# A change to a kernel

A Trainium2 kernel in raw Bass. Each change is traced through the code before it is run; then its result is given, and at the end why.

## The inputs

From the reference program:

~~~python
D_MODEL = 1024
BATCH = 1
SEQ = 512
DEPTH = 2
N_EVEN = (DEPTH + 1) // 2
N_ODD = DEPTH // 2
RMS_EPS = 1e-6
ROPE_THETA = 10000.0
Q_BLOCK = 128
GRID_W = 64
D_FF = 2816
A_HEADS = 4
A_DH = 64
A_QK = A_HEADS * 2 * A_DH
A_V = A_HEADS * 2 * A_DH
B_HEADS = 8
B_DH = 64
B_W = B_HEADS * B_DH
NA_ROWS = 8
NA_COLS = 16
C_WIDTH = 512
C_BLOCKS = 8
C_BW = C_WIDTH // C_BLOCKS
CONV_W = 4
RG_C = 8.0
D_HEADS = 8
D_NOPE = 64
D_ROPE = 32
D_VDIM = 64
D_Q_RANK = 256
D_KV_RANK = 128
EVEN_IN = 2 * A_QK + A_V + 3 * B_W
EVEN_MIX = A_V + B_W
ODD_IN = 2 * C_WIDTH + D_Q_RANK + D_KV_RANK + D_ROPE
ODD_MIX = C_WIDTH + D_HEADS * D_VDIM
kernel_name = "hybrid_diff_na_rglru_mla_encoder"
~~~

The reference program's inputs, by name, type and shape:

~~~text
x: float32 [1, 512, 1024]
ffn1_norm: float32 [2, 1024]
ffn1_wg: float32 [2, 1024, 2816]
ffn1_wu: float32 [2, 1024, 2816]
ffn1_wd: float32 [2, 2816, 1024]
mix_norm: float32 [2, 1024]
ffn2_norm: float32 [2, 1024]
ffn2_wg: float32 [2, 1024, 2816]
ffn2_wu: float32 [2, 1024, 2816]
ffn2_wd: float32 [2, 2816, 1024]
final_norm: float32 [1024]
ev_w_in: float32 [1, 1024, 3072]
ev_w_out: float32 [1, 1024, 1024]
diff_lam: float32 [1, 4, 64]
diff_subln: float32 [1, 128]
na_rpb: float32 [1, 8, 15, 31]
od_w_in: float32 [1, 1024, 1440]
od_w_out: float32 [1, 1024, 1024]
conv_w: float32 [1, 4, 512]
conv_b: float32 [1, 512]
rg_wa: float32 [1, 2, 8, 64, 64]
rg_ba: float32 [1, 2, 512]
rg_wx: float32 [1, 2, 8, 64, 64]
rg_bx: float32 [1, 2, 512]
rg_lam: float32 [1, 2, 512]
mla_gq: float32 [1, 256]
mla_gkv: float32 [1, 128]
mla_wuq: float32 [1, 256, 768]
mla_wukv: float32 [1, 128, 1024]
~~~

## The kernel

This version passes the check below. Parts that the changes do not touch are left out, as marked.

~~~python
from contextlib import ExitStack
import numpy as np
import concourse.bass as bass
from concourse import mybir
ACT = mybir.ActivationFunctionType
ALU = mybir.AluOpType
AX = mybir.AxisListType.X
F32 = mybir.dt.float32
F32R = mybir.dt.float32r
P = 128
SEQ, D, FF = 512, 1024, 2816
KD = D // P
TT = SEQ // P
NF = FF // P
PAIRS = NF // 2
UNIT = 2048
# ... lines 17 to 29 left out
NS = 3
WARM = 14
RP = PAIRS - NS
HALF = SEQ // 2
S1, S2, S3, S4 = range(4)
A11, A12, A21, A22 = range(4, 8)
B11, B21, B22 = range(4, 7)
STEPS = ((0, A11, B11), (0, A12, B21), (0, S2, S2), (0, S3, S3), (0, S1, S1), (0, S4, B22), (1, A11, B11),
         (0, A22, S4), (1, S2, S2), (1, A12, B21), (1, S1, S1), (1, S3, S3), (1, S4, B22), (1, A22, S4))
N_STEP = len(STEPS)
def build_trunk(nc, xT, units, gains, consts, colvec, lamvec, rpb, ident_d, perm_d, rope_a, rope_d, masks_d, last_gain, out):
    ctx = ExitStack()
    with ctx:
        def sem(name):
            return ctx.enter_context(nc.semaphore(name))
        def sb(name, shape, dt=F32, stack=ctx):
            return stack.enter_context(nc.sbuf_tensor(name, shape, dt))
        x = sb("x", [P, KD, SEQ])
        xg_mem = ExitStack()
        xgh = sb("xgh", [P, KD, SEQ], F32R, xg_mem)
        xgl = sb("xgl", [P, KD, SEQ], F32R, xg_mem)
        xg_mem.close()
        xg32 = sb("xg32", [P, 2 * KD, SEQ])
        raw = sb("raw", [P, 2, UNIT])
        wh = sb("wh", [P, 2, UNIT], F32R)
        wl = sb("wl", [P, 2, UNIT], F32R)
# ... lines 56 to 59 left out
        ones = sb("ones", [P, P])
        ident = sb("ident", [P, P])
        gain = sb("gain", [P, 7 * KD])
# ... lines 63 to 68 stand in the diff
        tmh_mem = sb("tmh", [P, 4 * 4 * HALF + 64], F32R, ffn_mem)
        tml_mem = sb("tml", [P, 4 * 4 * HALF + 64], F32R, ffn_mem)
        tmh, tml = (m[:, 0:16 * HALF].rearrange("p (t k n) -> p t k n", t=4, k=4) for m in (tmh_mem, tml_mem))
# ... lines 72 to 74 left out
        mc = sb("mc", [P, 2, 3, HALF], F32, ffn_mem)
# ... lines 76 to 83 left out
        ws = sb("ws", [P, 4, SEQ], F32, sum_mem)
        sum_mem.close()
        ash = sb("ash", [P, 2, SEQ], F32R, ffn_mem)
        asl = sb("asl", [P, 2, SEQ], F32R, ffn_mem)
# ... lines 88 to 176 left out
        ps = ctx.enter_context(nc.psum_tensor("ps", [P, 8, 512], F32))
        C_EPS, C_NLAM, C_KR = 0, 1, 2
        C_RN = 4
        C_NMX, C_SUM, C_CF = 12, 16, 24
        C_OSQ, C_REC = 88, 104
# ... lines 182 to 185 left out
        V_CW, V_CB, V_BA, V_BX, V_LAM, V_GQ, V_GKV, V_SUB = 0, 16, 20, 28, 36, 44, 46, 47
# ... lines 187 to 194 left out
        raw_in = [sem("raw_in0"), sem("raw_in1")]
        w_hi = sem("w_hi")
        w_lo = sem("w_lo")
        w_hi_part = sem("w_hi_part")
        w_lo_part = sem("w_lo_part")
        w_half = sem("w_half")
        x_new = sem("x_new")
# ... lines 202 to 213 left out
        s_sum = sem("s_sum")
        s_hi = sem("s_hi")
        s_lo = sem("s_lo")
# ... lines 217 to 222 stand in the diff
        y_done = sem("y_done")
        xt_done = sem("xt_done")
        xt_read = sem("xt_read")
# ... lines 226 to 231 left out
        def split_hi(act, c, p=0, n=UNIT):
            act.wait_ge(raw_in[c % 2], 16 * p + 16 * (c // 2 + 1))
            if c >= 2:
                act.wait_ge(w_half, 4 * p + 2 * (c - 1))
            nc.scalar.activation(wh[:, c % 2, 0:n], raw[:, c % 2, 0:n], ACT.Copy).then_inc(w_hi, 1)
        def split_lo(dve, c, p=0, n=UNIT):
            dve.wait_ge(w_hi, 2 * p + c + 1)
            nc.vector.tensor_tensor(wl[:, c % 2, 0:n], raw[:, c % 2, 0:n], wh[:, c % 2, 0:n].bitcast(F32),
                                    ALU.subtract).then_inc(w_lo, 1)
        def strip(buf, q):
            return buf.rearrange("p (m c) -> p m c", m=2)[:, :, q * 256:(q + 1) * 256]
        def start_act(act):
# ... lines 244 to 246 left out
            for q in range(4):
# ... lines 248 to 252 left out
                for b in (2 * q, 2 * q + 1):
                    nc.scalar.activation(xgh[:, b, :], x[:, b, :], ACT.Copy,
                                         scale=gain[:, b:b + 1]).then_inc(xg_hi, 1)
# ... lines 256 to 286 left out
        def split_lo_part(pool, c, q, nth):
# ... lines 288 to 292 left out
            ins = nc.gpsimd.tensor_tensor(wl[:, c % 2, quarter(q)], raw[:, c % 2, quarter(q)],
# ... lines 294 to 298 left out
        def three(dst, lh, ll, rh, rl, first, last, onto=False):
            nc.tensor.matmul(dst, lh, rh, start=first, stop=False, skip_group_check=onto)
            nc.tensor.matmul(dst, lh, rl, start=False, stop=False, skip_group_check=onto)
            return nc.tensor.matmul(dst, ll, rh, start=False, stop=last, skip_group_check=onto)
        def block_T(pe, dst, c, m, width=P, step=256, nt=KD, m_step=P):
# ... lines 304 to 309 left out
        def block_T2(pe, dsts, c, wait_x, step=256, m_step=P):
            s = c % 2
            for k in range(KD):
                if wait_x == 0 and k % 2 == 0:
                    if k < KD - 2:
                        pe.wait_ge(w_lo_part, k // 2 + 1)
                    else:
                        pe.wait_ge(w_lo, 1)
                if wait_x is not None:
                    pe.wait_ge(xg_lo, wait_x + k + 1)
                for m in range(2):
                    o = k * step + m * m_step
                    mm = three(dsts[m], wh[:, s, o:o + P], wl[:, s, o:o + P],
                               xgh[:, k, :], xgl[:, k, :], k == 0, k == KD - 1)
                    if k == KD - 1:
# ... lines 325 to 332 stand in the diff
                    dve.wait_ge(y_done, 7 * (n - 1) + b + 1)
                else:
# ... lines 335 to 341 stand in the diff
                    lo_x(dve, n, b)
        def lo_x(dve, n, b):
# ... lines 344 to 351 stand in the diff
                    act.wait_ge(x_new, 8 * (n - 1) + b + 1)
                else:
                    act.wait_ge(x_in[b // 2], 16)
                if n < 6 and b < held:
                    if b >= 6 and last_unit is not None:
                        act.wait_ge(w_half, 2 * (last_unit + 1))
                    nc.scalar.activation(xgh[:, b, :], x[:, b, :], ACT.Copy,
                                         scale=gain[:, n * KD + b:n * KD + b + 1]).then_inc(xg_hi, 1)
                if b == 0 and n:
                    act.wait_ge(ssum_done, n)
                if b == 1 and n:
                    act.wait_ge(sq_sum, 7 * n)
                if b >= 3:
                    act.wait_ge(sq_sum, 7 * n + b - 2)
                dst = acc[:, :] if b == 0 else sqt[:, b % 2, :]
                nc.scalar.activation(dst, x[:, b, :], ACT.Square).then_inc(sq_done, 1)
            for b in range(held, KD):
                act.wait_ge(w_half, 2 * (last_unit + 1))
                nc.scalar.activation(xgh[:, b, :], x[:, b, :], ACT.Copy,
                                     scale=gain[:, n * KD + b:n * KD + b + 1]).then_inc(xg_hi, 1)
# ... lines 372 to 391 left out
        def ffn_up_pe(pe, f, B, n, p):
# ... lines 393 to 405 left out
            if p:
                pe.wait_ge(a32_done, 22 * f + 2 * p)
            if p < NS - 1:
                for m in range(2):
                    block_T(pe, ps[:, 2 + m, :], c1, m, step=P, m_step=1024).then_inc(w_half, 1)
# ... lines 411 to 414 left out
        def slot(buf, B, j):
            q = j % 7
            half = B % 2 if q < 4 else 1 - B % 2
            return buf[:, half, (q % 4) * 512:(q % 4 + 1) * 512]
        def operand(B, j):
            x_, a, _ = STEPS[j]
            return ws[:, a, :] if a < A11 else raw[:, (B + x_) % 2, (a - A11) * 512:(a - A11 + 1) * 512]
# ... lines 422 to 427 left out
        def right_tiles(i):
            if i:
                return (b21h[:, :, :], b21l[:, :, :]) if i == 1 else (b22h[:, :, :], b22l[:, :, :])
# ... lines 431 to 450 stand in the diff
                pe.wait_ge(s_comb, combs - 4)
            if first and j == 0:
                pe.wait_ge(tg_done, 2 * NS * (f + 1))
            if first and j == 3:
                pe.wait_ge(a32_done, 22 * f + 2 * NS)
            if a == S2:
                pe.wait_ge(s_copy, copies + 1)
            if a == S1:
                pe.wait_ge(s_copy, copies + 2)
            if a == A22:
                pe.wait_ge(s_comb, combs + 2)
            bank = 4 * x_ + {A11: 0, S2: 0, S1: 0, A12: 1, S3: 2, A22: 2, S4: 3}[a]
            lh, ll = slot(wh, B, j), slot(wl, B, j)
# ... lines 464 to 466 left out
            mm.then_inc(*((w_half, 2) if j in (10, 13) else (s_prod, 1)))
# ... lines 468 to 470 left out
        def left_hi(act, f, B, r, j):
            x_, a, _ = STEPS[j]
            first = isinstance(r, int) and r == 0
# ... lines 474 to 476 left out
            elif not first:
                prod_wait(act, f, B, r - 1, j + 7)
# ... lines 479 to 485 stand in the diff
            ins.then_inc(w_hi if a == A22 else s_hi, 1)
        def left_lo(dve, f, B, r, j):
            x_, a, _ = STEPS[j]
            first = isinstance(r, int) and r == 0
            if a == A22:
                dve.wait_ge(w_hi, B + 2 * NS + 2 * r + x_ + 1)
            else:
                dve.wait_ge(s_hi, left_count(f, r, j) - (1 if first and j < 4 else 0))
            ins = nc.vector.tensor_tensor(slot(wl, B, j), operand(B, j), slot(wh, B, j).bitcast(F32), ALU.subtract)
            ins.then_inc(w_lo if a == A22 else s_lo, 1)
        def left_sum(dve, f, B, r, x_, i):
            first = isinstance(r, int) and r == 0
# ... lines 498 to 501 left out
            if i == 0:
                dve.wait_ge(raw_in[c % 2], 16 * r + 16 * (c // 2 + 1))
            if x_:
                dve.wait_ge(s_lo, left_count(f, r, (4, 2, 3, 5)[i]) - (1 if first and i in (1, 2) else 0))
# ... lines 506 to 512 stand in the diff
            prod_wait(act, f, B, r, j)
# ... lines 514 to 520 stand in the diff
            j = ((1, 4, 5, 7), (9, 11, 12, 13))[x_][i]
# ... lines 522 to 528 stand in the diff
                dst = tg[:, m, cols]
            else:
# ... lines 531 to 537 stand in the diff
        def prods_act(act, f, B, r, r_next, c_down=None):
            for j in range(N_STEP):
                if j in (0, 2, 4, 6, 8, 10):
                    copy_act(act, f, B, r, j)
                if j == 10 and r_next is None:
                    split_hi(act, c_down)
                if j == 6:
# ... lines 545 to 551 stand in the diff
                elif r_next is not None:
                    left_hi(act, f, B, r_next, j + 6 - N_STEP)
        def prods_dve(dve, f, B, r, r_next, c_down=None):
            for j in range(N_STEP):
# ... lines 556 to 562 left out
                if 8 <= j < 12 and r_next is not None:
                    left_sum(dve, f, B, r_next, 0, j - 8)
                if j + 5 < N_STEP:
# ... lines 566 to 578 stand in the diff
                else:
                    dve.wait_ge(s_sum, done + 2 * i - 3)
                nc.vector.tensor_tensor(tm32[:, dst], u, v, ALU.subtract).then_inc(s_sum, 1)
        def right_part(i):
# ... lines 583 to 592 stand in the diff
                act.wait_ge(xg_free, f + 1)
# ... lines 594 to 600 stand in the diff
            return (ash[:, k2, :], asl[:, k2, :]) if i % 2 == 0 else (tah[:, k2, :], tal[:, k2, :])
        def a_tile(i, k2, j=0):
            return a32[:, bass.ds(2 * i + 4 * j + k2, 1), :]
        def a_hi_act(act, f, i, j=0):
            for k2 in range(2):
                act.wait_ge(a32_done, 22 * f + 2 * i + 4 * j + k2 + 1)
                if i == 0 and k2 == 0 and isinstance(j, int):
                    act.wait_ge(s_lo, left_count(f, RP - 1, 12))
# ... lines 609 to 625 stand in the diff
                mm.then_inc(w_half, 1)
        def down_last_pe(pe, c, src):
            s = c % 2
            pe.wait_ge(w_lo, c + 1)
            for b in range(KD):
                for k2 in range(2):
                    o = k2 * D + b * P
                    mm = three(ps[:, b, :], wh[:, s, o:o + P], wl[:, s, o:o + P], *src(k2), False, k2 == 1)
                if b < KD - 1:
# ... lines 635 to 640 stand in the diff
            h, b = n // 4, n % 4 * 2
            tile = xg32[:, 0:KD, :].rearrange("p (j a) s -> p j (a s)", j=TT)
            return tile[:, 2 * h:2 * h + 2, b * P:(b + 2) * P]
# ... lines 644 to 649 left out
        def final_turn_pe(pe, n, f):
            h, b = n // 4, n % 4 * 2 + f
            pe.wait_ge(x_new, 8 * 5 + 8 * h + b + 1)
# ... lines 653 to 658 left out
        def final_pe(pe, c, src):
            s = c % 2
            pe.wait_ge(w_lo, c + 1)
# ... lines 662 to 704 left out
        def final_act(act):
            act.wait_ge(ssum_done, 6)
            act.wait_ge(w_half, 2 * U_FFN[3] + 4 * NS)
            act.dma_start(gain_row, last_gain.partition_broadcast(P)).then_inc(gain_in, 16)
            nc.scalar.activation(mc[:, 0, 0, 0:1], ones[:, 0:1], ACT.Sqrt)
            for h in range(2):
                for b in range(KD):
                    act.wait_ge(x_new, 8 * 5 + 8 * h + b + 1)
                    if h == 0 and b == 1:
                        act.wait_ge(sq_sum, 7 * 6)
                    if b >= 3:
                        act.wait_ge(sq_sum, 7 * 6 + 7 * h + b - 2)
                    dst = acc[:, tokens(h)] if b == 0 else sqt[:, b % 2, tokens(h)]
                    nc.scalar.activation(dst, x[:, b, tokens(h)], ACT.Square).then_inc(sq_done, 1)
                    if h and b == 3:
                        act.wait_ge(fnorm, 1)
                        nc.scalar.activation(col(C_OSQ, 2), ps[:, 0, 0:2], ACT.Sqrt, bias=col(C_EPS),
                                             scale=1.0 / D).then_inc(fnorm, 1)
                    if h and b == 4:
                        act.wait_ge(fnorm, 3)
                        final_scale_act(act, 0, 0, D).then_inc(out_a, 1)
                    if h and b >= 6:
                        ins = final_scale_act(act, 1, (b - 6) * SEQ, SEQ)
                        if b == 7:
                            ins.then_inc(out_a, 1)
            act.wait_ge(fnorm, 4)
            nc.scalar.activation(col(C_OSQ + 2, 2), ps[:, 4:6, 0:1].rearrange("p a o -> p (a o)"), ACT.Sqrt,
                                 bias=col(C_EPS), scale=1.0 / D).then_inc(fnorm, 1)
            act.wait_ge(fnorm, 6)
            final_scale_act(act, 3, 0, D).then_inc(out_a, 1)
# ... lines 735 to 738 left out
        def final_dve(dve, last_unit):
            for h in range(2):
                for b in range(KD):
                    if h == 0 or b < KD - 1:
                        dve.wait_ge(y_done, 7 * 6 - 7 + 8 * h + b + 1)
                    else:
                        dve.wait_ge(w_half, 2 * (last_unit + 1))
                    nc.vector.scalar_tensor_tensor(x[:, b, tokens(h)], ps[:, b, tokens(h)], 0.5, x[:, b, tokens(h)],
                                                   ALU.mult, ALU.add).then_inc(x_new, 1)
                    if h and b == 1:
                        dve.wait_ge(gain_in, 32)
                    if h and b:
                        final_read_dve(dve, b - 1)
                    if h and b == 3:
                        dve.wait_ge(fnorm, 2)
                        nc.vector.reciprocal(col(C_REC, 2), col(C_OSQ, 2)).then_inc(fnorm, 1)
            final_read_dve(dve, 7)
            dve.wait_ge(fnorm, 5)
            nc.vector.reciprocal(col(C_REC + 2, 2), col(C_OSQ + 2, 2)).then_inc(fnorm, 1)
            dve.wait_ge(fnorm, 6)
            dve.wait_ge(xt_read, 8)
            nc.vector.tensor_scalar(o_tile(2), o_tile(2), col(C_REC + 2), None, ALU.mult).then_inc(out_v, 1)
        def final_pool(pool):
            for h in range(2):
                for b in range(1, KD if h == 0 else KD - 1):
# ... lines 764 to 766 left out
                    nc.gpsimd.tensor_tensor(acc[:, tokens(h)], acc[:, tokens(h)], sqt[:, b % 2, tokens(h)],
                                            ALU.add).then_inc(sq_sum, 1)
        def ffn_pe(pe, f, B, n, last=False):
            for p in range(NS):
                ffn_up_pe(pe, f, B, n, p)
            prods_pe(pe, f, B, 0)
# ... lines 773 to 788 stand in the diff
                    split_hi(act, B + 2 * p + 1)
                if p == 0:
                    norm_act(act, n, 4)
# ... lines 792 to 808 left out
            with act.Fori(1, RP - 1) as r:
                prods_act(act, f, B, r, r + 1)
            c = B + 2 * PAIRS
# ... lines 812 to 827 stand in the diff
                                               rB[:, :], ALU.mult, ALU.mult).then_inc(xn_done, 1)
            if B:
                split_lo(dve, B + 1)
            norm_dve(dve, n)
            dve.wait_ge(rstd, n + 1)
            for p in range(NS):
                for m in range(2):
                    dve.wait_ge(w_half, 2 * (B + 2 * p) + m + 1)
                    if p:
                        dve.wait_ge(a32_done, 22 * f + 2 * p - 1 + m)
# ... lines 838 to 856 left out
                for m in range(2):
                    dve.wait_ge(w_half, 2 * (B + 2 * p + 1) + m + 1)
                    dve.wait_ge(s2_done, 2 * NS * f + 2 * p + m + 1)
                    nc.vector.tensor_tensor(a32[:, 2 * p + m, :], ps[:, 2 + m, :], sg[:, m, :],
                                            ALU.mult).then_inc(a32_done, 1)
# ... lines 862 to 869 left out
            with dve.Fori(1, RP - 1) as r:
                prods_dve(dve, f, B, r, r + 1)
# ... lines 872 to 887 stand in the diff
                pool.wait_ge(silu_done, 22 * f + m + 1)
                nc.gpsimd.tensor_tensor(sg[:, m % 2, :], sg[:, m % 2, :], rB[:, :], ALU.mult).then_inc(s2_done, 1)
# ... lines 890 to 2292 left out
        def _(dve):
# ... lines 2294 to 2305 left out
def unit_rows(w):
    n, d = w.shape
    return w.reshape(n // 256, 2, P, d).transpose(0, 2, 1, 3).reshape(-1, 2 * d)
def unit_quarters(w):
    return w.reshape(2, 4, P, 2, 512).transpose(0, 3, 2, 1, 4).reshape(-1, UNIT)
def padded(a):
    return np.concatenate([a, np.zeros((a.shape[0], UNIT - a.shape[1]), a.dtype)], axis=1)
# ... lines 2313 to 2321 stand in the diff
    inv = (1.0 / (np.float32(10000.0) ** (np.arange(0, dim, 2, dtype=np.float32) / np.float32(dim)))).astype(np.float32)
    ang = (inv[:, None] * np.arange(SEQ, dtype=np.float32)[None, :]).astype(np.float32)
    reps = 2 * (rows - first) // dim
# ... lines 2325 to 2342 left out
def kernel(**inputs):
# ... lines 2344 to 2347 left out
    parts = []
# ... lines 2349 to 2360 left out
    uq = np.concatenate([uq[:, :, 0:64].reshape(2 * P, 512), uq[:, [1, 3, 0, 2, 5, 7, 4, 6], 64:96].reshape(2 * P, 256)],
                        axis=1)
    uq = uq.reshape(2, P, 768).transpose(1, 0, 2).reshape(P, 1536)
    ukv = i["mla_wukv"][0].reshape(P, 8, 2, 64).transpose(0, 2, 1, 3).reshape(P, 1024)
# ... lines 2365 to 2371 stand in the diff
             i["ffn2_norm"][1], i["final_norm"]]
    taps = np.concatenate([channels(i["conv_w"][0, j]) for j in range(4)], axis=1)
    colvec = np.concatenate([taps, channels(i["conv_b"][0]), channels(i["rg_ba"][0].reshape(-1)),
# ... lines 2375 to 2396 left out
~~~

## The check

Each version is built for the chip and then run in the instruction-level simulator with its race detector on. The run must end, and the outputs must be finite and agree with the reference within bounds. A version can fail by a data race, a semaphore race, a deadlock, NaN or inf, wrong values, a read of memory that it has not written, or a refusal by the build. The simulator fills memory that was never written with NaN and refuses most reads of bytes that still belong to an earlier tile.

## Change 1, to the kernel above

~~~diff
--- before.py
+++ after.py
@@ -63,6 +63,9 @@
         cvec = sb("cvec", [P, 48])
         small = sb("small", [P, 136])
         sb("phase", [P, 16])
+        ring_mem = ExitStack()
+        ring = sb("ring", [P, 8, SEQ], F32R, ring_mem)
+        ring_mem.close()
         ffn_mem = ExitStack()
         a32 = sb("a32", [P, NF, SEQ], F32, ffn_mem)
         sb("tm_phase", [P, 48], F32, ffn_mem)
@@ -217,6 +220,7 @@
         s_prod = sem("s_prod")
         s_copy = sem("s_copy")
         s_comb = sem("s_comb")
+        x_part = sem("x_part")
         a32_done = sem("a32_done")
         a_hi = sem("a_hi")
         a_lo = sem("a_lo")
@@ -325,8 +329,8 @@
                         mm.then_inc(w_half, 1)
                 if wait_x is None and k == KD // 2 - 1:
                     mm.then_inc(xg_free, 1)
-        def finish_dve(dve, n, scale, last_unit, held=KD, split=None):
-            for b in range(KD):
+        def finish_dve(dve, n, scale, last_unit, held=KD, split=None, b0=0):
+            for b in range(b0, KD):
                 if b == KD // 2 and split is not None:
                     split_lo(dve, split)
                 if b < KD - 1:
@@ -335,7 +339,7 @@
                     dve.wait_ge(w_half, 2 * (last_unit + 1))
                 nc.vector.scalar_tensor_tensor(x[:, b, :], ps[:, b, :], scale, x[:, b, :],
                                                ALU.mult, ALU.add).then_inc(x_new, 1)
-                if b >= 1 and n < 6 and b <= held:
+                if b > b0 and n < 6 and b <= held:
                     lo_x(dve, n, b - 1)
             for b in range(held, KD) if held < KD else (KD - 1,):
                 if n < 6:
@@ -344,8 +348,8 @@
             dve.wait_ge(xg_hi, 8 * n + b + 1)
             nc.vector.scalar_tensor_tensor(xgl[:, b, :], x[:, b, :], gain[:, n * KD + b:n * KD + b + 1],
                                            xgh[:, b, :].bitcast(F32), ALU.mult, ALU.subtract).then_inc(xg_lo, 1)
-        def finish_act(act, n, last_unit=None, held=KD, split=None):
-            for b in range(KD):
+        def finish_act(act, n, last_unit=None, held=KD, split=None, blocks=range(KD)):
+            for b in blocks:
                 if b == KD // 2 and split is not None:
                     split_hi(act, split)
                 if n:
@@ -431,20 +435,20 @@
             return tuple(m[:, :, :].rearrange("p k s -> p (k s)")[:, 48:48 + 4 * HALF].rearrange("p (k n) -> p k n", k=4)
                          for m in (xgh, xgl))
         def left_count(f, r, j):
-            return (7 + 12 * RP) * f + 7 + 12 * r + j + 1 - (j >= 7)
+            return (38 + 12 * RP) * f + 7 + 12 * r + j + 1 - (j >= 7)
         def prod_wait(eng, f, B, r, j):
             if j in (10, 13):
                 eng.wait_ge(w_half, 2 * (B + 2 * NS + 2 * r) + (2 if j == 10 else 4))
             else:
-                eng.wait_ge(s_prod, 12 * RP * f + 12 * r + j + 1 - (j > 10))
+                eng.wait_ge(s_prod, (24 + 12 * RP) * f + 12 * r + j + 1 - (j > 10))
         def prod_pe(pe, f, B, r, j):
             x_, a, b = STEPS[j]
             first = isinstance(r, int) and r == 0
-            copies, combs = 6 * RP * f + 6 * r + 3 * x_, 8 * RP * f + 8 * r + 4 * x_
+            copies, combs = (12 + 6 * RP) * f + 6 * r + 3 * x_, (28 + 8 * RP) * f + 8 * r + 4 * x_
             if a == A22:
                 pe.wait_ge(w_lo, B + 2 * NS + 2 * r + x_ + 1)
             elif first and j < 2:
-                pe.wait_ge(s_lo, (7 + 12 * RP) * f + 11)
+                pe.wait_ge(s_lo, (38 + 12 * RP) * f + 11)
             else:
                 pe.wait_ge(s_lo, left_count(f, r, j))
             if a == A11 and not first:
@@ -479,7 +483,7 @@
             else:
                 act.wait_ge(w_half, 2 * (B + 2 * NS - (1 if j < 4 else 0)))
             if a < A11:
-                act.wait_ge(s_sum, (4 + 8 * RP) * f + 4 + 8 * r + 4 * x_ + a + 1)
+                act.wait_ge(s_sum, (24 + 8 * RP) * f + 4 + 8 * r + 4 * x_ + a + 1)
             else:
                 act.wait_ge(raw_in[c % 2], 16 * r + 16 * (c // 2 + 1))
             ins = nc.scalar.activation(slot(wh, B, j), operand(B, j), ACT.Copy)
@@ -506,7 +510,7 @@
             elif not first:
                 dve.wait_ge(s_lo, left_count(f, r - 1, (10, 8, 11, 12)[i]))
             if i in (1, 3):
-                dve.wait_ge(s_sum, (4 + 8 * RP) * f + 4 + 8 * r + 4 * x_ + i)
+                dve.wait_ge(s_sum, (24 + 8 * RP) * f + 4 + 8 * r + 4 * x_ + i)
             nc.vector.tensor_tensor(ws[:, i, :], u, v, op).then_inc(s_sum, 1)
         def copy_act(act, f, B, r, j):
             x_, a, _ = STEPS[j]
@@ -514,7 +518,7 @@
             nc.scalar.activation(mc[:, x_, (A11, S2, S1).index(a), :], ps[:, 4 * x_, 0:HALF],
                                  ACT.Copy).then_inc(s_copy, 1)
         def silu_act(act, f, r, m):
-            act.wait_ge(s_comb, 8 * RP * f + 8 * r + 3 + m)
+            act.wait_ge(s_comb, (28 + 8 * RP) * f + 8 * r + 3 + m)
             act.wait_ge(a32_done, 22 * f + 2 * NS + 2 * r - 1 + m)
             nc.scalar.activation(sg[:, m, :], tg[:, m, :], ACT.Silu).then_inc(silu_done, 1)
         def comb_dve(dve, f, B, r, x_, i):
@@ -522,7 +526,7 @@
             m, cols = ((0, slice(0, HALF)), (1, slice(HALF, SEQ)), (0, slice(HALF, SEQ)), (1, slice(0, HALF)))[i]
             bank, part = ((1, 0), (2, 2), (3, 2), (2, 1))[i]
             prod_wait(dve, f, B, r, j)
-            dve.wait_ge(s_copy, 6 * RP * f + 6 * r + 3 * x_ + (1, 3, 3, 3)[i])
+            dve.wait_ge(s_copy, (12 + 6 * RP) * f + 6 * r + 3 * x_ + (1, 3, 3, 3)[i])
             if x_ == 0:
                 if i == 0:
                     dve.wait_ge(silu_done, 22 * f + 2 * NS + 2 * r)
@@ -531,7 +535,7 @@
                 dst = a32[:, bass.ds(2 * NS + 2 * r + m, 1), cols]
             nc.vector.tensor_tensor(dst, ps[:, 4 * x_ + bank, 0:HALF], mc[:, x_, part, :], ALU.add).then_inc(s_comb, 1)
         def a_dve(dve, f, r, m):
-            dve.wait_ge(s_comb, 8 * RP * f + 8 * r + 7 + m)
+            dve.wait_ge(s_comb, (28 + 8 * RP) * f + 8 * r + 7 + m)
             dve.wait_ge(silu_done, 22 * f + 2 * NS + 2 * r + m + 1)
             a = a32[:, bass.ds(2 * NS + 2 * r + m, 1), :]
             nc.vector.tensor_tensor(a, a, sg[:, m, :], ALU.mult).then_inc(a32_done, 1)
@@ -545,7 +549,9 @@
                     silu_act(act, f, r, 0)
                 if j == 8:
                     silu_act(act, f, r, 1)
-                    if r_next is None:
+                    if r_next is None and f < 3:
+                        two_hi(act, f, c_down, 0)
+                    elif r_next is None:
                         a_hi_act(act, f, 0)
                 if j + 6 < N_STEP:
                     left_hi(act, f, B, r, j + 6)
@@ -566,13 +572,15 @@
                     left_lo(dve, f, B, r, j + 5)
                 elif r_next is not None:
                     left_lo(dve, f, B, r_next, j + 5 - N_STEP)
-                if j == 9 and r_next is None:
+                if j == 9 and r_next is None and f < 3:
+                    two_lo(dve, f, 0)
+                elif j == 9 and r_next is None:
                     a_lo_dve(dve, f, 0)
                 if j == 11 and r_next is None:
                     split_lo(dve, c_down)
         def right_sums(dve, f):
             b = [xn[:, 4 * (i // 2):4 * (i // 2) + 4, HALF * (i % 2):HALF * (i % 2 + 1)] for i in range(4)]
-            done = (4 + 8 * RP) * f
+            done = (24 + 8 * RP) * f
             for i, (dst, u, v) in enumerate(((0, b[1], b[0]), (2, b[3], b[1]), (1, b[3], tm32[:, 0]), (3, b[2], tm32[:, 1]))):
                 if i < 2:
                     dve.wait_ge(xn_done, 8 * f + 4 * (i + 1))
@@ -583,10 +591,10 @@
             rows, cols = ((slice(0, 4), slice(0, HALF)), (slice(4, 8), slice(0, HALF)), (slice(4, 8), slice(HALF, SEQ)))[i]
             return *right_tiles(i), xn[:, rows, cols]
         def sums_hi(act, f, t):
-            act.wait_ge(s_sum, (4 + 8 * RP) * f + (1, 3, 3, 4)[t])
+            act.wait_ge(s_sum, (24 + 8 * RP) * f + (1, 3, 3, 4)[t])
             nc.scalar.activation(tmh[:, t], tm32[:, t], ACT.Copy).then_inc(s_hi, 1)
         def sums_lo(dve, f, t):
-            dve.wait_ge(s_hi, (7 + 12 * RP) * f + t + 1)
+            dve.wait_ge(s_hi, (38 + 12 * RP) * f + t + 1)
             nc.vector.tensor_tensor(tml[:, t], tm32[:, t], tmh[:, t].bitcast(F32), ALU.subtract).then_inc(s_lo, 1)
         def right_hi(act, f, i):
             if i == 0:
@@ -594,7 +602,7 @@
             h, _, x32 = right_part(i)
             nc.scalar.activation(h, x32, ACT.Copy).then_inc(s_hi, 1)
         def right_lo(dve, f, i):
-            dve.wait_ge(s_hi, (7 + 12 * RP) * f + (11, 5, 6)[i])
+            dve.wait_ge(s_hi, (38 + 12 * RP) * f + (11, 5, 6)[i])
             h, l, x32 = right_part(i)
             nc.vector.tensor_tensor(l, x32, h.bitcast(F32), ALU.subtract).then_inc(s_lo, 1)
         def a_part(i, k2):
@@ -609,17 +617,17 @@
                 nc.scalar.activation(a_part(i, k2)[0], a_tile(i, k2, j), ACT.Copy).then_inc(a_hi, 1)
         def a_lo_dve(dve, f, i, j=0):
             for k2 in range(2):
-                dve.wait_ge(a_hi, 22 * f + 2 * i + 4 * j + k2 + 1)
+                dve.wait_ge(a_hi, 26 * f + 2 * i + 4 * j + k2 + 1)
                 h, l = a_part(i, k2)
                 nc.vector.tensor_tensor(l, a_tile(i, k2, j), h.bitcast(F32), ALU.subtract).then_inc(a_lo, 1)
         def down_pe(pe, f, c, i, j=0):
             s = c % 2
             pe.wait_ge(w_lo, 2 * j + c + 1)
-            pe.wait_ge(a_lo, 22 * f + 2 * i + 4 * j + 2)
+            pe.wait_ge(a_lo, 26 * f + 2 * i + 4 * j + 2)
             for k2 in range(2):
                 for b in range(KD):
                     if i == 0 and k2 == 0 and isinstance(j, int) and b in (0, 4):
-                        pe.wait_ge(s_comb, 8 * RP * (f + 1) - (0 if b else 4))
+                        pe.wait_ge(s_comb, ((28 + 8 * RP) * f + 8 * RP) - (0 if b else 4))
                     o = k2 * D + b * P
                     mm = three(ps[:, b, :], wh[:, s, o:o + P], wl[:, s, o:o + P], *a_part(i, k2),
                                i == 0 and isinstance(j, int) and k2 == 0, False)
@@ -635,6 +643,323 @@
                     mm.then_inc(y_done, 1)
                 else:
                     mm.then_inc(w_half, 2)
+        def d_base_sum(f):
+            return (24 + 8 * RP) * f + 4 + 8 * RP
+        def d_base_lo(f):
+            return (38 + 12 * RP) * f + 7 + 12 * RP
+        def d_base_prod(f):
+            return (24 + 12 * RP) * f + 12 * RP
+        def d_base_copy(f):
+            return (12 + 6 * RP) * f + 6 * RP
+        def d_base_comb(f):
+            return (28 + 8 * RP) * f + 8 * RP
+        def two_tile(f, p):
+            return 8 + 2 * p if p < 7 else 8 + 2 * (p - 7)
+        def two_part(p, k2):
+            if p < 7:
+                return (xgh[:, 6 + k2, :], xgl[:, 6 + k2, :]) if p % 2 == 0 else (ash[:, k2, :], asl[:, k2, :])
+            q = (p - 7) % 2 * 2 + k2
+            return ring[:, q, :], ring[:, 4 + q, :]
+        def two_free(c, p):
+            if p < 7:
+                return 2 * c + p - 1
+            return 2 * (c + (6, 7)[(p - 9) // 2]) + 1 + (p - 9) % 2
+        def two_hi(act, f, c, p):
+            for k2 in range(2):
+                if p < 7:
+                    act.wait_ge(a32_done, 22 * f + two_tile(f, p) + k2 + 1)
+                if k2 == 0 and p == 1:
+                    act.wait_ge(s_lo, left_count(f, RP - 1, 12))
+                if k2 == 0 and p >= 2 and p != 7 and p != 8:
+                    act.wait_ge(w_half, two_free(c, p))
+                if k2 == 0 and p == 7:
+                    act.wait_ge(s_lo, d_base_lo(f) + 7)
+                nc.scalar.activation(two_part(p, k2)[0], a32[:, two_tile(f, p) + k2, :], ACT.Copy).then_inc(a_hi, 1)
+        def two_lo(dve, f, p):
+            for k2 in range(2):
+                dve.wait_ge(a_hi, 26 * f + 2 * p + k2 + 1)
+                h, l = two_part(p, k2)
+                nc.vector.tensor_tensor(l, a32[:, two_tile(f, p) + k2, :], h.bitcast(F32), ALU.subtract).then_inc(a_lo, 1)
+        def half_unit_pe(pe, f, c, i, p0, k, b0, first, last):
+            s = (c + i) % 2
+            for p in (p0, p0 + 1):
+                pe.wait_ge(a_lo, 26 * f + 2 * p + 2)
+                for k2 in range(2):
+                    for b in range(4):
+                        o = ((p - p0) * 2 + k2) * 512 + b * P
+                        mm = three(ps[:, b0 + b, :], wh[:, s, o:o + P], wl[:, s, o:o + P], *two_part(p, k2),
+                                   first and p == p0 and k2 == 0, False)
+                mm.then_inc(w_half, 1)
+        def phases_pe(pe, f, c, n):
+            pe.wait_ge(s_comb, d_base_comb(f) - 4)
+            for i in range(3):
+                pe.wait_ge(w_lo, c + i + 1)
+                half_unit_pe(pe, f, c, i, 2 * i, 4, 0, i == 0, False)
+            pe.wait_ge(w_lo, c + 4)
+            pe.wait_ge(a_lo, 26 * f + 14)
+            s = (c + 3) % 2
+            for b in range(KD):
+                if b == 4:
+                    pe.wait_ge(s_comb, d_base_comb(f))
+                for k2 in range(2):
+                    o = k2 * D + b * P
+                    mm = three(ps[:, b, :], wh[:, s, o:o + P], wl[:, s, o:o + P], *two_part(6, k2),
+                               b >= 4 and k2 == 0, b < 4 and k2 == 1)
+                if b < 4:
+                    mm.then_inc(y_done, 1)
+                elif b in (4, 7):
+                    mm.then_inc(w_half, 1)
+            for j in range(N_STEP):
+                d_prod_pe(pe, f, c + 4, 0, n, j)
+            for i, p0 in ((6, 7), (7, 9)):
+                pe.wait_ge(w_lo, c + i + 1)
+                half_unit_pe(pe, f, c, i, p0, 4, 4, False, False)
+            for j in range(N_STEP):
+                d_prod_pe(pe, f, c + 8, 1, n, j)
+            pe.wait_ge(w_lo, c + 11)
+            pe.wait_ge(a_lo, 26 * (f + 1))
+            s = (c + 10) % 2
+            for b in range(4):
+                for k in range(4):
+                    o = k * 512 + b * P
+                    mm = three(ps[:, 4 + b, :], wh[:, s, o:o + P], wl[:, s, o:o + P], *two_part(11 + k // 2, k % 2),
+                               False, k == 3)
+                mm.then_inc(*((y_done, 1) if b < 3 else (w_half, 2)))
+        def d_right_tiles(i):
+            if i:
+                return right_tiles(i)
+            return tuple(m[:, 4:6, :].rearrange("p k s -> p (k s)").rearrange("p (k n) -> p k n", k=4)
+                         for m in (xgh, xgl))
+        def d_right(b, k):
+            if b < B11:
+                return tmh[:, b, k, :], tml[:, b, k, :]
+            h, l = d_right_tiles((B11, B21, B22).index(b))
+            return h[:, k, :], l[:, k, :]
+        def d_quad(i):
+            return a32[:, 4 * (i // 2):4 * (i // 2) + 4, HALF * (i % 2):HALF * (i % 2 + 1)]
+        T_PLACE = (0, 3, 1, 2)
+        def d_quad_hi(act, f, c, i):
+            if i == 0:
+                act.wait_ge(a32_done, 22 * f + 8)
+                act.wait_ge(w_half, 2 * c)
+            nc.scalar.activation(d_right_tiles(i)[0], d_quad((0, 2, 3)[i]), ACT.Copy).then_inc(s_hi, 1)
+        def d_quad_lo(dve, f, i):
+            dve.wait_ge(s_hi, d_base_lo(f) + i + 1)
+            h, l = d_right_tiles(i)
+            nc.vector.tensor_tensor(l, d_quad((0, 2, 3)[i]), h.bitcast(F32), ALU.subtract).then_inc(s_lo, 1)
+        def d_right_sum(dve, f, i):
+            b = [d_quad(q) for q in range(4)]
+            dst, u, v = ((b[0], b[1], b[0]), (b[1], b[3], b[1]), (b[3], b[3], b[0]), (b[2], b[2], b[3]))[i]
+            if i >= 2:
+                dve.wait_ge(s_sum, d_base_sum(f) + 2 * i - 3 + (i == 2))
+            nc.vector.tensor_tensor(dst, u, v, ALU.subtract).then_inc(s_sum, 1)
+        T_ORDER = (0, 2, 1, 3)
+        def d_sums_hi(act, f, i):
+            act.wait_ge(s_sum, d_base_sum(f) + i + 1)
+            t = T_ORDER[i]
+            nc.scalar.activation(tmh[:, t], d_quad(T_PLACE[t]), ACT.Copy).then_inc(s_hi, 1)
+        def d_sums_lo(dve, f, i):
+            dve.wait_ge(s_hi, d_base_lo(f) + 3 + i + 1)
+            t = T_ORDER[i]
+            nc.vector.tensor_tensor(tml[:, t], d_quad(T_PLACE[t]), tmh[:, t].bitcast(F32),
+                                    ALU.subtract).then_inc(s_lo, 1)
+        def d_left_count(f, h, j):
+            return d_base_lo(f) + 7 + 12 * h + j + 1 - (j >= 7)
+        def d_comb_count(f, h, x_):
+            return d_base_comb(f) + 12 * h + (8 if h else 6) * x_
+        def d_prod_wait(eng, f, S, h, j):
+            if j in (10, 13):
+                eng.wait_ge(w_half, 2 * S + (2 if j == 10 else 4))
+            else:
+                eng.wait_ge(s_prod, d_base_prod(f) + 12 * h + j + 1 - (j > 10))
+        def d_bank(a):
+            return ps[:, {A11: 0, S2: 0, S1: 0, A12: 1, S3: 2, A22: 2, S4: 3}[a], 0:HALF]
+        def d_prod_pe(pe, f, S, h, n, j):
+            x_, a, b = STEPS[j]
+            copies = d_base_copy(f) + 6 * h + 3 * x_
+            if a == A22:
+                pe.wait_ge(w_lo, S + x_ + 1)
+            else:
+                pe.wait_ge(s_lo, d_left_count(f, h, j))
+            if x_ == 0 and h and a == A11:
+                pe.wait_ge(x_new, 8 * n + 4)
+            if x_ == 0 and not h and a in (A11, A12, S3, S4):
+                pe.wait_ge(x_part, 4 * f + {A11: 1, A12: 2, S3: 3, S4: 4}[a])
+            if x_ and a == A11:
+                pe.wait_ge(s_copy, copies)
+            if x_ and a == A12:
+                pe.wait_ge(s_comb, d_comb_count(f, h, 0) + 2)
+            if x_ and a == S3 and h:
+                pe.wait_ge(s_comb, d_comb_count(f, h, 0) + 8)
+            elif x_ and a == S3:
+                pe.wait_ge(x_new, 8 * n + 2)
+            if a == S2:
+                pe.wait_ge(s_copy, copies + 1)
+            if a == S1:
+                pe.wait_ge(s_copy, copies + 2)
+            if a == A22:
+                pe.wait_ge(s_comb, d_comb_count(f, h, x_) + 4)
+            lh, ll = slot(wh, S, j), slot(wl, S, j)
+            for k in range(4):
+                mm = three(d_bank(a), lh[:, k * P:(k + 1) * P], ll[:, k * P:(k + 1) * P], *d_right(b, k),
+                           k == 0 and a in (A11, A12, S3, S4), k == 3, a in (S2, S1, A22))
+            mm.then_inc(*((w_half, 2) if j in (10, 13) else (s_prod, 1)))
+        def d_left_hi(act, f, S, h, j):
+            x_, a, _ = STEPS[j]
+            c = S + x_
+            if j >= 7:
+                d_prod_wait(act, f, S, h, j - 7)
+            else:
+                act.wait_ge(w_half, 2 * (S - (1 if j < 4 else 0)))
+            if a < A11:
+                act.wait_ge(s_sum, d_base_sum(f) + 4 + 8 * h + 4 * x_ + a + 1)
+            else:
+                act.wait_ge(raw_in[c % 2], 16 * (c // 2 + 1))
+            ins = nc.scalar.activation(slot(wh, S, j), operand(S, j), ACT.Copy)
+            ins.then_inc(w_hi if a == A22 else s_hi, 1)
+        def d_left_lo(dve, f, S, h, j):
+            x_, a, _ = STEPS[j]
+            if a == A22:
+                dve.wait_ge(w_hi, S + x_ + 1)
+            else:
+                dve.wait_ge(s_hi, d_left_count(f, h, j))
+            ins = nc.vector.tensor_tensor(slot(wl, S, j), operand(S, j), slot(wh, S, j).bitcast(F32), ALU.subtract)
+            ins.then_inc(w_lo if a == A22 else s_lo, 1)
+        def d_left_sum(dve, f, S, h, x_, i):
+            c = S + x_
+            q = [raw[:, c % 2, n * 512:(n + 1) * 512] for n in range(4)]
+            u, v, op = ((q[2], q[3], ALU.add), (ws[:, S1, :], q[0], ALU.subtract),
+                        (q[0], q[2], ALU.subtract), (q[1], ws[:, S2, :], ALU.subtract))[i]
+            if i == 0:
+                dve.wait_ge(raw_in[c % 2], 16 * (c // 2 + 1))
+            if x_:
+                dve.wait_ge(s_lo, d_left_count(f, h, (4, 2, 3, 5)[i]))
+            elif h:
+                dve.wait_ge(s_lo, d_left_count(f, 0, (10, 8, 11, 12)[i]))
+            else:
+                dve.wait_ge(w_half, 2 * (S - 1))
+            if i in (1, 3):
+                dve.wait_ge(s_sum, d_base_sum(f) + 4 + 8 * h + 4 * x_ + i)
+            nc.vector.tensor_tensor(ws[:, i, :], u, v, op).then_inc(s_sum, 1)
+        def d_copy_act(act, f, S, h, j):
+            x_, a, _ = STEPS[j]
+            d_prod_wait(act, f, S, h, j)
+            nc.scalar.activation(mc[:, x_, (A11, S2, S1).index(a), :], d_bank(A11), ACT.Copy,
+                                 scale=0.5).then_inc(s_copy, 1)
+        def d_comb_dve(dve, f, S, h, x_, i):
+            j = ((1, 4, 5, 7), (9, 11, 12, 13))[x_][i]
+            m, cols = ((0, slice(0, HALF)), (1, slice(HALF, SEQ)), (0, slice(HALF, SEQ)), (1, slice(0, HALF)))[i]
+            a, part = ((A12, 0), (S3, 2), (S4, 2), (A22, 1))[i]
+            b = 4 * h + 2 * x_ + m
+            done = d_comb_count(f, h, x_) + (2 * i if h or i < 3 else 5)
+            if h == 0:
+                dve.wait_ge(x_part, 4 * f + b + 1)
+            dve.wait_ge(s_copy, d_base_copy(f) + 6 * h + 3 * x_ + (1, 3, 3, 3)[i])
+            nc.vector.tensor_tensor(x[:, b, cols], x[:, b, cols], mc[:, x_, part, :], ALU.add).then_inc(s_comb, 1)
+            d_prod_wait(dve, f, S, h, j)
+            dve.wait_ge(s_comb, done + 1)
+            ins = nc.vector.scalar_tensor_tensor(x[:, b, cols], d_bank(a), 0.5, x[:, b, cols], ALU.mult, ALU.add)
+            ins.then_inc(s_comb if h or i < 2 else x_new, 1)
+        def phases_act(act, f, c, n):
+            two_hi(act, f, c, 1)
+            split_hi(act, c + 1)
+            for i in range(3):
+                d_quad_hi(act, f, c, i)
+            two_hi(act, f, c, 2)
+            for i in range(2):
+                d_sums_hi(act, f, i)
+            two_hi(act, f, c, 3)
+            split_hi(act, c + 2)
+            for i in range(2, 4):
+                d_sums_hi(act, f, i)
+            two_hi(act, f, c, 4)
+            two_hi(act, f, c, 5)
+            split_hi(act, c + 3)
+            two_hi(act, f, c, 6)
+            for j in range(6):
+                d_left_hi(act, f, c + 4, 0, j)
+            d_pair_act(act, f, c, 0, c + 4, c + 6, 7)
+            two_hi(act, f, c, 8)
+            split_hi(act, c + 7)
+            two_hi(act, f, c, 9)
+            finish_act(act, n + 1, blocks=range(0, 2))
+            two_hi(act, f, c, 10)
+            finish_act(act, n + 1, blocks=range(2, 4))
+            for j in range(6):
+                d_left_hi(act, f, c + 8, 1, j)
+            d_pair_act(act, f, c, 1, c + 8, c + 10, 11)
+            two_hi(act, f, c, 12)
+            split_hi(act, c + PAIRS)
+            finish_act(act, n + 1, blocks=range(4, KD))
+        def d_pair_act(act, f, c, h, S, c_next, p_next):
+            for j in range(N_STEP):
+                if j in (0, 2, 4, 6, 8, 10):
+                    d_copy_act(act, f, S, h, j)
+                if j == 8:
+                    two_hi(act, f, c, p_next)
+                if j == 10:
+                    split_hi(act, c_next)
+                if j + 6 < N_STEP:
+                    d_left_hi(act, f, S, h, j + 6)
+        def phases_dve(dve, f, c, n):
+            two_lo(dve, f, 1)
+            split_lo(dve, c + 1)
+            for i in range(3):
+                d_quad_lo(dve, f, i)
+            for i in range(2):
+                d_right_sum(dve, f, i)
+            two_lo(dve, f, 2)
+            for i in range(2, 4):
+                d_right_sum(dve, f, i)
+            two_lo(dve, f, 3)
+            split_lo(dve, c + 2)
+            two_lo(dve, f, 4)
+            for i in range(4):
+                d_sums_lo(dve, f, i)
+            two_lo(dve, f, 5)
+            split_lo(dve, c + 3)
+            two_lo(dve, f, 6)
+            for i in range(4):
+                d_left_sum(dve, f, c + 4, 0, 0, i)
+            for j in range(3):
+                d_left_lo(dve, f, c + 4, 0, j)
+            for b in range(4):
+                dve.wait_ge(y_done, 7 * n + b + 1)
+                nc.vector.scalar_tensor_tensor(x[:, b, :], ps[:, b, :], 0.5, x[:, b, :],
+                                               ALU.mult, ALU.add).then_inc(x_part, 1)
+            for j in range(3, 5):
+                d_left_lo(dve, f, c + 4, 0, j)
+            d_pair_dve(dve, f, 0, c + 4, c + 6, 7)
+            two_lo(dve, f, 8)
+            split_lo(dve, c + 7)
+            two_lo(dve, f, 9)
+            lo_x(dve, n + 1, 0)
+            lo_x(dve, n + 1, 1)
+            two_lo(dve, f, 10)
+            for i in range(4):
+                d_left_sum(dve, f, c + 8, 1, 0, i)
+            lo_x(dve, n + 1, 2)
+            lo_x(dve, n + 1, 3)
+            for j in range(5):
+                d_left_lo(dve, f, c + 8, 1, j)
+            d_pair_dve(dve, f, 1, c + 8, c + 10, 11)
+            two_lo(dve, f, 12)
+            split_lo(dve, c + PAIRS)
+            dve.wait_ge(s_comb, d_base_comb(f) + 28)
+            finish_dve(dve, n + 1, 0.5, c + PAIRS - 1, b0=4)
+        def d_pair_dve(dve, f, h, S, c_next, p_next):
+            for j in range(N_STEP):
+                i = {1: (0, 0), 4: (0, 1), 5: (0, 2), 7: (0, 3), 9: (1, 0), 11: (1, 1), 12: (1, 2), 13: (1, 3)}.get(j)
+                if i is not None:
+                    d_comb_dve(dve, f, S, h, *i)
+                if j < 4:
+                    d_left_sum(dve, f, S, h, 1, j)
+                if j + 5 < N_STEP:
+                    d_left_lo(dve, f, S, h, j + 5)
+                if j == 9:
+                    two_lo(dve, f, p_next)
+                if j == 11:
+                    split_lo(dve, c_next)
         def o_tile(j):
             return xg32[:, 2 * j:2 * j + 2, :].rearrange("p a s -> p (a s)")
         def o_pair(n):
@@ -773,16 +1098,16 @@
             with pe.Fori(1, RP) as r:
                 prods_pe(pe, f, B, r)
             c = B + 2 * PAIRS
+            if not last:
+                phases_pe(pe, f, c, n)
+                return
             down_pe(pe, f, c, 0)
             with pe.Fori(0, (PAIRS - 3) // 2) as j:
                 for t in (1, 2):
                     down_pe(pe, f, c + t, t, j)
             down_pe(pe, f, c + 9, 9)
-            pe.wait_ge(a_lo, 22 * (f + 1))
-            if last:
-                final_pe(pe, c + 10, lambda k2: a_part(10, k2))
-            else:
-                down_last_pe(pe, c + 10, lambda k2: a_part(10, k2))
+            pe.wait_ge(a_lo, 26 * f + 22)
+            final_pe(pe, c + 10, lambda k2: a_part(10, k2))
         def ffn_act(act, f, B, n, last):
             for p in range(NS):
                 if B or p:
@@ -812,16 +1137,14 @@
             prods_act(act, f, B, RP - 1, None, c)
             if f == 0:
                 setup_act(act)
+            if not last:
+                phases_act(act, f, c, n)
+                return
             with act.Fori(0, (PAIRS - 1) // 2) as j:
                 for t in (1, 2):
                     split_hi(act, c + t, j)
                     a_hi_act(act, f, t, j)
-            if not last:
-                split_hi(act, c + PAIRS)
-            if last:
-                final_act(act)
-            else:
-                finish_act(act, n + 1)
+            final_act(act)
         def ffn_dve(dve, f, B, n, last):
             def normed(k):
                 nc.vector.scalar_tensor_tensor(xn[:, k, :], x[:, k, :], gain[:, n * KD + k:n * KD + k + 1],
@@ -872,16 +1195,14 @@
             prods_dve(dve, f, B, RP - 1, None, c)
             if f == 0:
                 setup_dve(dve)
+            if not last:
+                phases_dve(dve, f, c, n)
+                return
             with dve.Fori(0, (PAIRS - 1) // 2) as j:
                 for t in (1, 2):
                     split_lo(dve, c + t, j)
                     a_lo_dve(dve, f, t, j)
-            if not last:
-                split_lo(dve, c + PAIRS)
-            if last:
-                final_dve(dve, c + PAIRS - 1)
-            else:
-                finish_dve(dve, n + 1, 0.5, c + PAIRS - 1)
+            final_dve(dve, c + PAIRS - 1)
         def ffn_pool(pool, f, B, n):
             pool.wait_ge(rstd, n + 1)
             for m in range(2 * NS):
@@ -2313,9 +2634,16 @@
 def unit_quadrants(w):
     k, n = w.shape
     return w.reshape(KD, P, n // 256, 2, P).transpose(2, 1, 3, 0, 4).reshape(-1, UNIT)
-def ffn_units(wg, wu, wd):
+def unit_four(w):
+    return w.reshape(4, P, 512).transpose(1, 0, 2).reshape(P, UNIT)
+def down_units(wd):
+    quads = unit_quadrants(wd[0:1024])
+    four = [[unit_four(wd[t * P:(t + 4) * P, q * 512:(q + 1) * 512]) for t in (8, 12, 16)] for q in range(2)]
+    return np.concatenate(four[0] + [unit_rows(wd[20 * P:22 * P]), quads[0:2 * P], four[1][0], four[1][1],
+                                     quads[2 * P:4 * P], four[1][2]])
+def ffn_units(wg, wu, wd, last=False):
     g, u = (unit_quadrants(w).reshape(PAIRS, 1, P, UNIT) for w in (wg, wu))
-    return [np.concatenate([g, u], axis=1).reshape(-1, UNIT), unit_rows(wd)]
+    return [np.concatenate([g, u], axis=1).reshape(-1, UNIT), unit_rows(wd) if last else down_units(wd)]
 def channels(v):
     return v.reshape(-1, P).T
 def rope_rows(dim, rows, first):
@@ -2365,7 +2693,7 @@
     wo = np.concatenate([i["od_w_out"][0][512:1024], i["od_w_out"][0][0:512]])
     parts += [unit_cols(od[:, 0:512]), unit_cols(od[:, 1024:1280]), unit_cols(ckv_kr), gates.reshape(P, UNIT),
               unit_cols(od[:, 512:1024]), padded(ukv), padded(uq), unit_rows(wo)]
-    parts += ffn_units(i["ffn2_wg"][1], i["ffn2_wu"][1], i["ffn2_wd"][1])
+    parts += ffn_units(i["ffn2_wg"][1], i["ffn2_wu"][1], i["ffn2_wd"][1], True)
     units = np.concatenate(parts)
     assert units.shape == (N_UNITS * P, UNIT)
     norms = [i["ffn1_norm"][0], i["mix_norm"][0], i["ffn2_norm"][0], i["ffn1_norm"][1], i["mix_norm"][1],
~~~

### Trace

**1. Hunks in order.**
- `ring` [P,8,512] F32R is opened and closed before `ffn_mem`, so it lies under `a32`.
- A semaphore `x_part` is added.
- `finish_dve` gains `b0` and `finish_act` gains `blocks`.
- Per-`f` strides change: s_hi/s_lo 7+12RP to 38+12RP, s_prod to 24+12RP, s_copy to 12+6RP, s_comb to 28+8RP, s_sum to 24+8RP, a_hi/a_lo 22 to 26.
- `prods_act`/`prods_dve` call `two_hi`/`two_lo` for f<3.
- A new phase block for PE, Act and DVE replaces the row-ordered down projection. It touches, among others, PSUM banks 0-7, xgh/xgl, ash/asl, `ring`, `a32`, ws, tmh/tml, b21/b22, mc and x.
- f=3 keeps the old path.
- The host packing `down_units` is new.

**2. Strides.** s_lo in the new block: 3 quads + 4 sums + 2×12 left = 31, and 7+31=38. s_prod: 2×12=24. s_copy: 2×6. s_sum: 4+16=20, and 4+20=24. s_comb for h=0: four first additions plus two closing ones per `x_`, so 6×2=12; for h=1: 8×2=16; the total is 28. a_hi: 13 pairs×2=26. All agree. The last FFN waits on `26 * f + 22`, which is right after three FFNs of 26.

**3. w_half and y_done.** Units c..c+2 give 1 per pair, so 2 each. Unit c+3 gives `b in (4, 7)`, which is 2. Units c+4, c+5, c+8 and c+9 give 2 at j=10 and j=13. Units c+6 and c+7 give 2 each, and c+10 gives 2 at b=3. That is 11 units and 22 increments, in unit order. y_done is 4+3=7. x_new is 4 from `d_comb_dve` with h=0, i=2,3 (blocks 0,1,2,3 in that order) plus 4 from `finish_dve(b0=4)`, so 8.

**4. Host packing.** Units: three of `four[0]` (tiles 8-19, columns 0-511), rows 20-21, two quads, `four[1][0]`, `four[1][1]`, two quads, `four[1][2]`: 11 units, as the assertion on N_UNITS needs. `unit_four` puts k at k·512, which matches `o = ((p - p0) * 2 + k2) * 512 + b * P`. Pairs 7-12 map back to tiles 8-19. Quads of `wd[0:1024]` have the layout that `operand` reads: m0k0-3, m0k4-7, m1k0-3, m1k4-7.

**5. In-place right sums.** The old code forms T0=b1-b0, T2=b3-b1, T1=b3-T0, T3=b2-T1. The new code puts T0 in quad 0, T2 in quad 1, T1 in quad 3 and T3 in quad 2, and `T_PLACE = (0, 3, 1, 2)` matches. i=2 waits for base+2 and i=3 for base+3, so the reads of T0 and T1 are ordered. Act's readings of quads 0, 2 and 3 end before the sums, because each `d_quad_lo` waits for its s_hi.

**6. Is a same-engine write after read left open there?** Sum 0 reads quad 1 and sum 1 overwrites it with no wait between them; likewise `d_quad_lo(0)` reads quad 0 and sum 0 writes it. Older lines, such as `left_sum` waiting on DVE's own s_lo, do guard such a case. The Trainium skill calls VectorE's queue strict FIFO and says the next op starts after the pipe empties unless it is not held, and its measured stale cases are read after write. Here the later write likely cannot reach elements before an earlier instruction has read them in order. Whether the detector demands more is not printed, so this stays as residual risk.

**7. Ring against a32.** Eight slots of 512 are exactly tiles 0-7, which hold the quads. `two_hi` p=7 waits for `d_base_lo(f) + 7`, so every quad and sum has been split. The low halves follow through a_hi. Reuse: p=9 waits 2(c+6)+1 (p=7 consumed), p=10 waits 2(c+6)+2, p=11 waits 2(c+7)+1, p=12 waits 2(c+7)+2. All right.

**8. xgh rows 6-7 and ash.** p=2 waits 2c+1 (p=0 done), p=3 waits 2c+2, p=6 waits 2c+5 (p=4 done). p=1 waits for the last S4 low part, the last reader of ws, which ash/asl overlie. The first new `d_left_sum` writes ws after `w_half >= 2 * (S - 1)` = 2(c+3), when pair 5 is finished. p=0 has no wait for a free buffer, and the placement of b21/b22 is in left-out lines. The printed right tile in xgh spans only flat 48 to 1072, so rows 6-7 do not meet it.

**9. PSUM banks.** Units c..c+2 open banks 0-3; c+3 closes them and opens 4-7, which stay open until c+10. The pair products touch only banks 0-3, so no start clears bits of banks 4-7. h=0 waits for x_part 1,2,3,4 before the starts in banks 0,1,2,3. For `x_`=1, A11 waits for 3 copies, A12 for comb +2, and S3 for x_new 8n+2, which is bank 2's second read. S4 follows S3's wait on the same queue, and bank 3 was read before that. A22 waits for comb +4, after S3's result in bank 2 is read. h=1 starts at x_new 8n+4. Sound.

**10. d_comb_dve values.** h=0: `done` is 0,2,4,5 and the waits are 1,3,5,6, matching increments 1|2, 3|4, 5, 6. `mc` is scaled by 0.5 and the PSUM part by 0.5, so x gains half of the product sum. Copies for h=1 cannot overwrite mc early, since h=1's first product waits for every h=0 combination.

**11. Deadlock walk.** Act: pairs 1-6, left 0-5 of c+4; j=4 needs w_half 2(c+4), unit c+3, which needs pair 6 and w_lo c+4. DVE supplies both before its left parts. x_part needs y_done from unit c+3; DVE reaches it after left_lo 2, and PE does not need x_part for it. Later, Act's j=4 of c+8 needs unit c+7, hence `two_lo(10)`, which DVE issues before the left sums. `split_hi(c+6)` at j=10 waits 2(c+5), set by product 10. w_hi/w_lo stay in unit order, since A22 of `x_`=1 is split at j=7 (Act) and j=8 (DVE), before c+6. No cycle.

**12. Finishing.** Act writes xgh rows 0-3 early, while the h=1 B11 tile is in rows 4-5; rows 4-7 wait for x_new 8n+5 onward, after PE finished the pairs. `finish_dve` waits for s_comb base+28 before rereading x. `lo_x` covers 0-3 by hand and 4-7 inside the function, each once.

**13. Left-out lines.** The DMA feed, the setup code and the mixer's early writes into FFN memory are not printed; tmh and a32 rows now live longer.

**14. Weighing.** Nothing printed shows a certain fault. The riskiest new access is the ring write over `a32` tiles 0-7, closed by `act.wait_ge(s_lo, d_base_lo(f) + 7)`. The largest residual risks are step 6 and unseen aliasing. The forecast is a pass.

Verdict before the run: it passes the check (chance of passing: 66 in 100).

### Result

The version passed the check.

## Why change 1 passed

A near version failed with a data race:

~~~text
RaceCondition: Single-core race (core 0)
READ(wh) without proper synchronization with prior op WRITE(wh) which is Activation instruction #248, but this READ is only synchronized with Activation instructions through #247.
Prior Instruction I-9761 : ACT Activation wait:S[raw_in0]>=224 out=[dt.float32r@wh_set:[[4096, 128], [1, 512]]] in=[dt.float32@raw_set:[[4096, 128], [1, 512]], 0, 1, 0] func=ActivationFunctionType.Copy  update:S[s_hi]++1
Current Instruction I-12988 : DVE TensorTensor wait:S[s_hi]>=8 out=[dt.float32r@wl_set:[[4096, 128], [1, 512]]] in=[dt.float32@raw_set:[[4096, 128], [1, 512]], dt.float32@wh_set:[[4096, 128], [1, 512]]] op=AluOpType.subtract  update:S[s_lo]++1
~~~

From that version to this one (the hunks that bear on the fault; 7 others are left out):

~~~diff
--- before.py
+++ after.py
@@ -765,7 +765,7 @@
                                     ALU.subtract).then_inc(s_lo, 1)
         def d_left_count(f, h, j):
-            return 31 * f + 7 + 12 * h + j + 1 - (j >= 7)
+            return d_base_lo(f) + 7 + 12 * h + j + 1 - (j >= 7)
         def d_comb_count(f, h, x_):
-            return 28 * f + 12 * h + (8 if h else 6) * x_
+            return d_base_comb(f) + 12 * h + (8 if h else 6) * x_
         def d_prod_wait(eng, f, S, h, j):
             if j in (10, 13):
~~~

The near version broke at the base of a new counter. `s_hi` and `s_lo` are not cleared before the phases. With RP = 11 - 3 = 8, they stand at `d_base_lo(0)` = 7 + 96 = 103 when FFN 0 enters them. Three quads and four sums bring them to 110, so the first left operand of the new products is number 111.

`return d_base_lo(f) + 7 + 12 * h + j + 1 - (j >= 7)` gives 111 for f = 0, h = 0, j = 0. The near version had `31 * f + 7 + 12 * h + j + 1 - (j >= 7)`, which gives 8. That count was passed long before.

The message shows this pair. I-12988 on DVE waits `S[s_hi]>=8` and reads `wh`. I-9761 on ACT waits `raw_in0>=224`, which is 16·(26//2 + 1), the load of unit 26 = c + 4 with c = 22. It writes that `wh` slot and increments `s_hi`.

The rule comes from the message: a read must be synchronized with another engine's write through a wait that covers it. The same hunk moves `d_comb_count` from `28 * f` to `d_base_comb(f)`, a base of 64 at f = 0. The effect of that line and of the other edits alone was not run.

On a chip. No chip run of this version is shown, and a pass in the simulator leaves that open.

The trace in hindsight. The forecast was right. Step 2 came nearest: it recounted 31 new increments on `s_lo` and 7 + 31 = 38, and called the strides matching. It never evaluated `d_left_count` itself, where f = 0 must give 111; the near version used that 31 as its whole stride, without the 7 + 12 * RP that each FFN adds before the phases, and it raced already at f = 0, where the base is missing. Step 14 ranked the ring write over `a32` first, while the near version broke at the left operands' `s_hi` wait. The pass leaves open whether the detector demands a wait for an in-order write after read on DVE; it shows only that step 6's pairs, in which the overwriting sum itself reads the quad that it writes, drew no report. The pass does settle, for the simulator, the aliasing that steps 8 and 13 left to unprinted lines.

To carry over. When a new phase reuses a semaphore that is never cleared, evaluate each new wait helper at its first use, f = 0 included, and compare it with the increments already made; a correct per-layer stride does not show that the base is included.
